# A change to a kernel

A Trainium2 kernel in Tile for eight cores. Each change is traced through the code before it is run; then its result is given, and at the end why.

## The inputs

From the reference program:

~~~python
D_MODEL = 2048
BATCH = 1
SEQ = 256
DEPTH = 1
GLA_HEADS = 4
GLA_DK = D_MODEL // 2
GLA_DV = D_MODEL
GLA_HK = GLA_DK // GLA_HEADS
GLA_HV = GLA_DV // GLA_HEADS
GLA_RANK = 16
GLA_TAU = 16.0
GLA_CHUNK = 64
FOX_HEADS = 16
FOX_HD = D_MODEL // FOX_HEADS
FOX_BLOCK = 128
FOX_W = FOX_HEADS * FOX_HD
D_FF = 4 * D_MODEL
N_MOD = 6
EPS = 1e-6
IN_SIZES = (GLA_DK, GLA_DK, GLA_DV, GLA_DV, GLA_RANK,
            FOX_W, FOX_W, FOX_W, FOX_HEADS,
            D_MODEL, D_MODEL)
D_IN = 2 * GLA_DK + 2 * GLA_DV + GLA_RANK + 3 * FOX_W + FOX_HEADS + 2 * D_MODEL
kernel_name = "hybrid_gla_fox_adaln_block"
_drawn_inputs = setup_float32
def setup_float32(seed: int = 0) -> dict:
    key = jax.random.key(0)
    ks = jax.random.split(key, 20)
    f32 = jnp.float32
    nrm = lambda k, shape, s: jax.random.normal(k, shape, f32) * s
    D = D_MODEL
    return {
        "x": nrm(ks[0], (BATCH, SEQ, D), 1.0),
        "c": nrm(ks[1], (BATCH, D), 1.0),
        "w_ada": nrm(ks[2], (DEPTH, D, N_MOD * D), 0.5 * D ** -0.5),
        "b_ada": nrm(ks[3], (DEPTH, N_MOD * D), 0.01),
        "g_norm1": 1.0 + nrm(ks[4], (DEPTH, D), 0.05),
        "w_in": nrm(ks[5], (DEPTH, D, D_IN), D ** -0.5),
        "w_gla_a_up": nrm(ks[6], (DEPTH, GLA_RANK, GLA_DK), GLA_RANK ** -0.5),
        "b_gla_a": 1.0 + nrm(ks[7], (DEPTH, GLA_DK), 0.5),
        "g_gla_out": 1.0 + nrm(ks[8], (DEPTH, GLA_HV), 0.05),
        "b_fox_f": 2.0 + nrm(ks[9], (DEPTH, FOX_HEADS), 1.0),
        "w_proj_gla": nrm(ks[10], (DEPTH, GLA_DV, D), GLA_DV ** -0.5),
        "w_proj_fox": nrm(ks[11], (DEPTH, FOX_W, D), FOX_W ** -0.5),
        "w_out": nrm(ks[12], (DEPTH, D, D), D ** -0.5),
        "g_norm2": 1.0 + nrm(ks[13], (DEPTH, D), 0.05),
        "w_ff1": nrm(ks[14], (DEPTH, D, D_FF), D ** -0.5),
        "w_ff2": nrm(ks[15], (DEPTH, D_FF, D), D_FF ** -0.5),
        "g_final": 1.0 + nrm(ks[16], (D,), 0.05),
    }
def setup_float32(seed=0):
    import zlib
    import numpy as np
    out = dict(_drawn_inputs(seed))
    spreads = {}
    factors = {'b_ada': 3.465, 'g_norm1': 4.654, 'g_gla_out': 8.0, 'g_norm2': 8.0}
    for name, (base, spread) in spreads.items():
        noise = np.random.default_rng([zlib.crc32(name.encode()), seed]).standard_normal(out[name].shape)
        drawn = base * np.exp(spread * noise) if base else spread * noise
        out[name] = __import__('jax').numpy.asarray(drawn.astype(out[name].dtype))
    for name, factor in factors.items():
        out[name] = (out[name] * factor).astype(out[name].dtype)
    return out
def setup_inputs():
    return {k: jnp.asarray(v).astype(jnp.bfloat16) for k, v in setup_float32(0).items()}
~~~

## The kernel

This version passes the check below. Lines that stand in the diff are not repeated here, as marked.

~~~python
from contextlib import ExitStack
import numpy as np
import concourse.bass as bass
from concourse import mybir
F32 = mybir.dt.float32
BF = mybir.dt.bfloat16
ALU = mybir.AluOpType
ACTF = mybir.ActivationFunctionType
AX = mybir.AxisListType
G8 = [list(range(8))]
D = 2048
S = 256
EPS = 1e-6
OFF_GQ, OFF_GK, OFF_GV, OFF_GG, OFF_GA = 0, 1024, 2048, 4096, 6144
OFF_FQ, OFF_FK, OFF_FV, OFF_FF = 6160, 8208, 10256, 12304
OFF_GATE_A, OFF_GATE_B = 12320, 14368
def input_shard_spec():
    a8 = ("core_a", "core_b", "hbm")
    a4 = ("core_a", "core_b")
    return {
        "w_gla_a_up": (None, None, a4),
        "b_gla_a": (None, a4),
        "g_gla_out": (None, "hbm"),
        "b_fox_f": (None, a8),
        "g_norm1": (None, a8),
        "g_norm2": (None, a8),
        "w_proj_gla": (None, None, a8),
        "w_proj_fox": (None, None, a8),
        "w_out": (None, None, a8),
        "w_ff1": (None, None, a8),
# ... lines 31 to 37 stand in the diff
    V, A, P, T, SP = nc.vector, nc.scalar, nc.gpsimd, nc.tensor, nc.sync
    out = outs[0][0]
    x = ins["x"][0]
    w_in = ins["w_in"][0].rearrange("(j p) n -> p j n", p=128)
# ... lines 42 to 48 stand in the diff
    def rsqrt(dst, src, n):
        A.activation(dst[:], src[:], ACTF.Ln, scale=1.0 / n, bias=eps_t[:])
        A.activation(dst[:], dst[:], ACTF.Exp, scale=-0.5)
    def sigmoid(p, name):
        s = f2(name)
        l = f2(name + "_l")
        A.activation(l[:], p[:], ACTF.Abs)
        V.tensor_scalar(s[:], p[:], 0.0, None, op0=ALU.min)
        A.activation(l[:], l[:], ACTF.Exp, scale=-1.0)
        A.activation(l[:], l[:], ACTF.Ln, bias=1.0)
        P.tensor_tensor(s[:], s[:], l[:], op=ALU.subtract)
        A.activation(s[:], s[:], ACTF.Exp)
        return s
    def w8(shape, name):
        return wp.tile(shape, BF, name=name, tag="w8")
    def f2(name, shape=(128, 2, 256)):
        return act.tile(list(shape), F32, name=name, tag="f2", bufs=8)
# ... lines 66 to 71 stand in the diff
    ob_all = cst.tile([128, 8, 512], BF, name="ob_all")
    oa_in = cst.tile([128, 512], BF, name="oa_in")
    oa_all = cst.tile([128, 8, 512], BF, name="oa_all")
    ssq_in = cst.tile([1, 256], F32, name="ssq_in")
    ssq_all = cst.tile([8, 256], F32, name="ssq_all")
    mg_in = [cst.tile([128, 256], BF, name=f"mg_in{b}") for b in range(2)]
    mg_all = [cst.tile([128, 8, 256], BF, name=f"mg_all{b}") for b in range(2)]
    xg_in = [cst.tile([128, 256], BF, name=f"xg_in{b}") for b in range(2)]
# ... lines 80 to 94 stand in the diff
        cc.wait_inc(sems[sem_i], inc, acquire=[dst[:]])
    pid = SP.partition_id()
# ... lines 97 to 179 stand in the diff
            if r // 2 == c // 2:
                pair_tab[c, r, :] = 1.0
# ... lines 182 to 260 stand in the diff
    A.activation(fab[f34, :], p_s[f34, :], ACTF.Abs, bias=bff32[f34, :])
    fmin = act.tile([34, 256], F32, name="fmin")
    V.tensor_scalar(fmin[f34, :], p_s[f34, :], bff32[f34, :], 0.0, op0=ALU.add, op1=ALU.min)
    A.activation(fab[f34, :], fab[f34, :], ACTF.Exp, scale=-1.0)
    A.activation(fab[f34, :], fab[f34, :], ACTF.Ln, bias=1.0)
    V.tensor_tensor(fmin[f34, :], fmin[f34, :], fab[f34, :], op=ALU.subtract)
    fone = act.tile([34, 256], F32, name="fone")
# ... lines 268 to 276 stand in the diff
        A.activation(la[:, b, :], p_a[:, b, :], ACTF.Abs, bias=par[:, 16 + b : 17 + b])
        V.tensor_scalar(lm[:, b, :], p_a[:, b, :], par[:, 16 + b : 17 + b], 0.0, op0=ALU.add, op1=ALU.min)
    A.activation(la[:], la[:], ACTF.Exp, scale=-1.0)
    A.activation(la[:], la[:], ACTF.Ln, bias=1.0)
    V.tensor_tensor(lm[:], lm[:], la[:], op=ALU.subtract)
    bc = f2("bc", (128, 2, 4, 64))
    bcf = bc[:].rearrange("p b c s -> p (b c s)")
    V.tensor_tensor_scan(bcf, rst[:], lm[:].rearrange("p b t -> p (b t)"), 0.0, op0=ALU.mult, op1=ALU.add)
    eb = f2("eb", (128, 512))
    enb = f2("enb", (128, 512))
    ekd = f2("ekd", (128, 8, 64))
    bc8 = bc[:].rearrange("p b c s -> p (b c) s")
    A.activation(eb[:], bcf, ACTF.Exp, scale=1.0 / 16.0)
    A.activation(enb[:], bcf, ACTF.Exp, scale=-1.0 / 16.0)
    V.tensor_tensor(ekd[:], bc8[:, :, 63:64].to_broadcast([128, 8, 64]), bc8, op=ALU.subtract)
    A.activation(ekd[:], ekd[:], ACTF.Exp, scale=1.0 / 16.0)
    etot = act.tile([128, 2, 4], F32, name="etot")
# ... lines 294 to 300 stand in the diff
    q1x = act.tile([128, 2, 64], BF, name="q1x")
    for b in range(2):
        P.tensor_scalar(q0x[:, b, 0, :], qd[:, b, 128:192], etot[:, b, 1:2], None, op0=ALU.mult)
        P.tensor_scalar(q0x[:, b, 1, :], qd[:, b, 192:256], e12[:, b : b + 1], None, op0=ALU.mult)
        P.tensor_scalar(q1x[:, b, :], qd[:, b, 192:256], etot[:, b, 2:3], None, op0=ALU.mult)
    p_gk = proj_fm(w_gk, "p_gk")
    ki = act.tile([128, 2, 256], BF, name="ki")
# ... lines 308 to 343 stand in the diff
        for i in range(3):
            T.transpose(p_pt[:, h, 128 * i : 128 * i + 128], pr[:, h, 128 * i : 128 * i + 128], ident[:])
        V.tensor_copy(prT[:, h, :], p_pt[:, h, :])
    aT = act.tile([128, 2, 256], BF, name="aT")
    P.memset(aT[:], 0.0)
    p_at = [bank([128, 256], F32, f"p_at{i}") for i in range(2)]
    for j in range(4):
        t0 = 64 * j
        dst = p_at[j // 2]
        rows = slice(64 * (j % 2), 64 * (j % 2) + 64)
        for b in range(2):
            T.matmul(dst[rows, t0 : t0 + 64], ki[:, b, t0 : t0 + 64], qd[:, b, t0 : t0 + 64], start=(b == 0), stop=(b == 1))
        if j < 3:
            for b in range(2):
                T.matmul(dst[rows, t0 + 64 : t0 + 128], kd[:, b, t0 : t0 + 64], qd[:, b, t0 + 64 : t0 + 128], start=(b == 0), stop=(b == 1))
        if j == 0:
            for b in range(2):
                T.matmul(dst[rows, 128:256], kd[:, b, 0:64], q0x[:, b, :, :].rearrange("p c s -> p (c s)"), start=(b == 0), stop=(b == 1))
        if j == 1:
            for b in range(2):
# ... lines 364 to 441 stand in the diff
        for j in range(16):
            T.matmul(p_pb[:, b, :], wpb[:, j, 128 * b : 128 * b + 128], ob_all[:, j // 2, 256 * (j % 2) : 256 * (j % 2) + 256], start=(j == 0), stop=(j == 15))
        V.tensor_tensor(t1[:, b, :], sgb[:, b, :], p_pb[:, b, :], op=ALU.mult)
    mtmp = f2("mtmp")
    for b in range(2):
        p_pa = bank([128, 256], F32, f"p_pa{b}")
        for j in range(16):
            T.matmul(p_pa[:], wpa[:, j, 128 * b : 128 * b + 128], oa_all[:, j // 2, 256 * (j % 2) : 256 * (j % 2) + 256], start=(j == 0), stop=(j == 15))
# ... lines 450 to 455 stand in the diff
        for t in range(2):
            T.transpose(p_xc[:, b, 128 * t : 128 * t + 128], xc[:, t, 128 * b : 128 * b + 128], ident[:])
    A.copy(xcT[:], p_xc[:])
# ... lines 459 to 505 stand in the diff
        rows = slice(32 * q, 32 * q + 32)
        for i in range(4):
            src, b = 2 * q + i // 2, i % 2
            T.matmul(p_fin[rows, 128 * i : 128 * i + 128], x1_all[:, src, 32 * b : 32 * b + 32], ident[:], start=(i == 0), stop=False, tile_position=(0, 32 * q))
        for t in range(2):
            T.matmul(p_fin[rows, :], selt[:, t, :], y_all[q][:, t, :], start=False, stop=(t == 1), tile_position=(0, 32 * q))
    fj = act.tile([128, 512], BF, name="fj", tag="rb")
    fs = act.tile([128, 1], F32, name="fs")
    A.activation(fj[:], p_fin[:], ACTF.Square, accum_out=fs[:])
    p_n = bank([128, 1], F32, "p_n")
    T.matmul(p_n[:], bsel[:], fs[:], start=True, stop=True)
    fr = act.tile([128, 1], F32, name="fr")
    rsqrt(fr, p_n, D)
# ... lines 519 to 525 stand in the diff
~~~

## The check

Each version is built for the chip and then run in the instruction-level simulator with its race detector on. The run must end, and the outputs must be finite and agree with the reference within bounds. A version can fail by a data race, a semaphore race, a deadlock, NaN or inf, wrong values, a read of memory that it has not written, or a refusal by the build. The simulator fills memory that was never written with NaN and refuses most reads of bytes that still belong to an earlier tile. Tile gives a tile its slot at its first write; tiles of one tag take their slots in the order in which the code first writes them, while other ready work may be reordered; a deadlock over slots is found when the kernel is built.

## Change 1, to the kernel above

~~~diff
--- before.py
+++ after.py
@@ -31,7 +31,9 @@
         "w_ff2": (None, a8, None),
     }
 def kernel(tc, ins, outs):
+    E = mybir.EngineType
     with ExitStack() as st:
+        st.enter_context(tc.manual_schedule(engines={E.PE, E.SP}))
         _body(tc, ins, outs, st)
 def _body(tc, ins, outs, st):
     nc = tc.nc
@@ -42,7 +44,7 @@
     w_ada = ins["w_ada"][0].rearrange("(p j) n -> p j n", j=16)
     cst = st.enter_context(tc.sbuf_pool(name="cst", bufs=1))
     act = st.enter_context(tc.sbuf_pool(name="act", bufs=1))
-    wp = st.enter_context(tc.sbuf_pool(name="wp", bufs=9))
+    wp = st.enter_context(tc.sbuf_pool(name="wp", bufs=10))
     ps = st.enter_context(tc.psum_pool(name="ps", bufs=8))
     eps_t = cst.tile([128, 1], F32, name="eps_t")
     V.memset(eps_t[:], EPS)
@@ -66,6 +68,8 @@
     def bank(shape, dt, name):
         return ps.tile(shape, dt, name=name, tag="bank")
     A.preload_act_table_set("natural_log_exp_and_others")
+    xn_in = cst.tile([128, 16, 32], BF, name="xn_in")
+    xn_all = cst.tile([128, 8, 512], BF, name="xn_all")
     mod_in = cst.tile([128, 4], F32, name="mod_in")
     mod_all = cst.tile([128, 8, 4], F32, name="mod_all")
     ob_in = cst.tile([128, 512], BF, name="ob_in")
@@ -80,15 +84,17 @@
     xg_all = [cst.tile([128, 8, 256], BF, name=f"xg_all{b}") for b in range(2)]
     sq2_in = cst.tile([1, 256], F32, name="sq2_in")
     sq2_all = cst.tile([8, 256], F32, name="sq2_all")
-    m2_in = cst.tile([128, 4], F32, name="m2_in")
-    m2_all = cst.tile([128, 8, 4], F32, name="m2_all")
+    s2_in = cst.tile([128, 2], F32, name="s2_in")
+    s2_all = cst.tile([128, 8, 2], F32, name="s2_all")
+    t2_in = cst.tile([128, 2], F32, name="t2_in")
+    t2_all = cst.tile([128, 8, 2], F32, name="t2_all")
     x1_in = cst.tile([128, 8, 64], BF, name="x1_in")
     x1_all = cst.tile([128, 8, 64], BF, name="x1_all")
-    y_all = [cst.tile([128, 2, 512], BF, name=f"y_all{q}") for q in range(4)]
+    y_all = [ob_all[:, 2 * q : 2 * q + 2, :] for q in range(4)]
     f_in = [cst.tile([128, 256], BF, name=f"f_in{h}") for h in range(2)]
-    f_all = [cst.tile([128, 8, 256], BF, name=f"f_all{h}") for h in range(2)]
-    shared = [mod_all, ob_all, oa_all, ssq_all, *mg_all, *xg_all, sq2_all, m2_all, x1_all, *y_all, *f_all]
-    cc = st.enter_context(tc.collective(replica_groups=G8, shared_outs=[t[:] for t in shared], sems=len(shared)))
+    f_all = [xn_all[:, 4 * h : 4 * h + 4, :].rearrange("p a (b f) -> p (a b) f", b=2) for h in range(2)]
+    shared = [mod_all, ob_all, oa_all, ssq_all, *mg_all, *xg_all, sq2_all, s2_all, x1_all, xn_all, t2_all]
+    cc = st.enter_context(tc.collective(replica_groups=G8, shared_outs=[t[:] for t in shared], sems=19))
     sems = list(cc.sems)
     def xchg(dst, src, sem_i, **kw):
         inc = cc.remote_dma_broadcast_einops(dst[:], src[:], remote_sem=sems[sem_i], **kw)
@@ -97,83 +103,112 @@
     hid = pid // 2
     cT = act.tile([128, 16], BF, name="cT")
     A.dma_start(out=cT[:], in_=ins["c"][0].rearrange("(p j) -> p j", j=16))
-    xs = w8([128, 2, D], "xs")
-    xv = x.rearrange("(t p) d -> p t d", p=128)
-    for t in range(2):
-        SP.dma_start(out=xs[:, t, :], in_=xv[:, t, :])
+    xr = act.tile([128, 512], BF, name="xr")
+    SP.dma_start(out=xr[:], in_=x.rearrange("t (q c) -> q t c", q=4)[:, bass.ds(pid * 32, 32), :])
     prow = act.tile([20, 128], BF, name="prow")
-    SP.dma_start(
-        out=prow[0:12, :],
-        in_=ins["b_ada"][0].rearrange("(h c b p) -> c h b p", h=6, c=8, p=128)[bass.ds(pid, 1)][0],
-    )
     for i, nm in enumerate(("g_norm1", "g_norm2", "b_gla_a", "g_gla_out")):
         A.dma_start(out=prow[12 + 2 * i : 14 + 2 * i, :], in_=ins[nm][0].rearrange("(b p) -> b p", p=128))
     bff = act.tile([34, 1], BF, name="bff")
-    A.dma_start(out=bff[32:34, :], in_=ins["b_fox_f"][0].rearrange("(p o) -> p o", o=1))
     aup = act.tile([16, 256], BF, name="aup")
-    A.dma_start(out=aup[:], in_=ins["w_gla_a_up"][0])
+    gsink = act.tile([1, 8], F32, name="gsink")
+    gsinkb = act.tile([1, 8], BF, name="gsinkb")
+    ngate = [0]
+    def gate(ap):
+        k = ngate[0]
+        ngate[0] += 1
+        dst = gsink if ap.dtype == F32 else gsinkb
+        SP.dma_start(out=dst[0:1, k : k + 1], in_=ap)
     wada = {}
     def load_ada(ch):
         wada[ch] = w8([128, 16, 256], f"wada{ch}")
         SP.dma_start(out=wada[ch][:], in_=w_ada[:, :, bass.ds(pid * 256 + ch * D, 256)])
     load_ada(0)
     load_ada(1)
+    SP.dma_start(
+        out=prow[0:12, :],
+        in_=ins["b_ada"][0].rearrange("(h c b p) -> c h b p", h=6, c=8, p=128)[bass.ds(pid, 1)][0],
+    )
+    A.dma_start(out=bff[32:34, :], in_=ins["b_fox_f"][0].rearrange("(p o) -> p o", o=1))
+    A.dma_start(out=aup[:], in_=ins["w_gla_a_up"][0])
+    def load_win(name, off, idx, pieces=1):
+        t = w8([128, 16, 256], name)
+        n = 16 // pieces
+        for k in range(pieces):
+            SP.dma_start(out=t[:, n * k : n * k + n, :], in_=w_in[:, n * k : n * k + n, bass.ds(idx * 256 + off, 256)])
+        return t
+    def load_nat(name, ap):
+        t = w8([128, 16, 256], name)
+        SP.dma_start(out=t[:], in_=ap)
+        return t
+    ident = cst.tile([128, 128], BF, name="ident")
+    P.memset(ident[:], 0.0)
+    P.affine_select(out=ident[:], in_=ident[:], compare_op=ALU.not_equal, fill=1.0, base=0, pattern=[[-1, 128]], channel_multiplier=1)
+    bsel = cst.tile([128, 128], F32, name="bsel")
+    P.memset(bsel[:], 0.0)
+    for k in range(4):
+        P.affine_select(out=bsel[:], in_=bsel[:], compare_op=ALU.not_equal, fill=1.0, base=-32 * k, pattern=[[0, 4], [-1, 32]], channel_multiplier=1)
+    ones_bf = cst.tile([128, 1], BF, name="ones_bf")
+    V.memset(ones_bf[:], 1.0)
+    ones8 = cst.tile([8, 128], F32, name="ones8")
+    V.memset(ones8[:], 1.0)
+    ones128 = cst.tile([128, 128], BF, name="ones128")
+    V.memset(ones128[:], 1.0)
+    rst = cst.tile([128, 512], F32, name="rst")
+    V.memset(rst[:], 1.0)
+    V.memset(rst[:].rearrange("p (c s) -> p c s", s=64)[:, :, 0:1], 0.0)
+    ce = act.tile([128, 16], F32, name="ce")
+    A.activation(ce[:], cT[:], ACTF.Exp, scale=-1.0)
+    V.tensor_scalar_add(ce[:], ce[:], 1.0)
+    V.reciprocal(ce[:], ce[:])
+    cond = act.tile([128, 16], BF, name="cond")
+    V.tensor_tensor(cond[:], ce[:], cT[:], op=ALU.mult)
+    f34 = slice(32, 34)
+    ss = act.tile([128, 1], F32, name="ss")
+    xsq = act.tile([128, 512], BF, name="xsq")
+    V.scalar_tensor_tensor(out=xsq[:], in0=xr[:], scalar=1.0, op0=ALU.mult, in1=xr[:], op1=ALU.mult, accum_out=ss[:])
+    p_n1 = bank([128, 1], F32, "p_n1")
+    T.matmul(p_n1[:], bsel[:], ss[:], start=True, stop=True)
+    rs = act.tile([128, 1], F32, name="rs")
+    rsqrt(rs, p_n1, D)
+    xnr = act.tile([128, 512], BF, name="xnr")
+    V.tensor_scalar(xnr[:], xr[:], rs[:], None, op0=ALU.mult)
+    p_xt = bank([128, 4, 128], BF, "p_xt")
+    for jj in range(4):
+        T.transpose(p_xt[:, jj, :], xnr[:, 128 * jj : 128 * jj + 128], ident[:])
+    V.tensor_copy(xn_in[:].rearrange("p (q j) t -> p q j t", q=4), p_xt[:].rearrange("p j (q t) -> p q j t", q=4))
+    xchg(xn_all, xn_in, 16, repeat="R p j t -> S p R (j t)")
+    gate(xn_in[0:1, 0, 0:1])
+    w_fq = load_win("w_fq", OFF_FQ, pid, pieces=2)
+    pp = bank([128, 32], BF, "pp")
+    T.transpose(pp[:, 0:20], prow[:], ident[0:20, 0:20])
+    par = act.tile([128, 20], F32, name="par")
+    V.tensor_copy(par[:], pp[:, 0:20])
+    def ada(ch, dst):
+        for b in range(2):
+            for j in range(16):
+                T.matmul(dst[:, b : b + 1], wada[ch][:, j, 128 * b : 128 * b + 128], cond[:, j : j + 1], start=(j == 0), stop=(j == 15))
+    def ada_late(ch):
+        p = bank([128, 2], F32, f"p_ada{ch}")
+        ada(ch, p)
+        return p
+    pm = bank([128, 4], F32, "pm")
+    ada(0, pm[:, 0:2])
+    ada(1, pm[:, 2:4])
+    mt = act.tile([128, 2], F32, name="mt")
+    V.tensor_tensor(mod_in[:, 0:2], pm[:, 0:2], par[:, 0:2], op=ALU.add)
+    V.tensor_tensor(mt[:], pm[:, 2:4], par[:, 2:4], op=ALU.add)
+    V.scalar_tensor_tensor(out=mod_in[:, 2:4], in0=mt[:], scalar=1.0, op0=ALU.add, in1=par[:, 12:14], op1=ALU.mult)
+    xchg(mod_all, mod_in, 0, repeat="R p f -> S p R f")
+    gate(mod_in[0:1, 2:3])
+    w_fk = load_win("w_fk", OFF_FK, pid)
     w_s = act.tile([128, 16, 64], BF, name="w_s")
     P.memset(w_s[:], 0.0)
     SP.dma_start(out=w_s[:, :, 0:16], in_=w_in[:, :, OFF_GA : OFF_GA + 16])
     SP.dma_start(out=w_s[:, :, 32:34], in_=w_in[:, :, bass.ds(pid * 2 + OFF_FF, 2)])
-    def load_win(name, off, idx):
-        t = w8([128, 16, 256], name)
-        SP.dma_start(out=t[:], in_=w_in[:, :, bass.ds(idx * 256 + off, 256)])
-        return t
-    xn = act.tile([128, 2, D], BF, name="xn", tag="s4a")
-    xnT = act.tile([128, 16, 256], BF, name="xnT", tag="s4b")
     w_gq = load_win("w_gq", OFF_GQ, hid)
     w_gk = load_win("w_gk", OFF_GK, hid)
-    w_fq = load_win("w_fq", OFF_FQ, pid)
-    w_fk = load_win("w_fk", OFF_FK, pid)
+    w_fv = load_win("w_fv", OFF_FV, pid)
     w_gv = load_win("w_gv", OFF_GV, pid)
-    w_fv = load_win("w_fv", OFF_FV, pid)
-    w_gg = load_win("w_gg", OFF_GG, pid)
-    w_ga = load_win("w_ga", OFF_GATE_A, pid)
-    w_gb = load_win("w_gb", OFF_GATE_B, pid)
-    for ch in range(2, 6):
-        load_ada(ch)
-    def load_nat(name, ap):
-        t = w8([128, 16, 256], name)
-        SP.dma_start(out=t[:], in_=ap)
-        return t
-    wpb = load_nat("wpb", ins["w_proj_fox"][0].rearrange("(j p) n -> p j n", p=128))
-    wpa = load_nat("wpa", ins["w_proj_gla"][0].rearrange("(j p) n -> p j n", p=128))
-    wo = load_nat("wo", ins["w_out"][0].rearrange("(j p) n -> p j n", p=128))
-    w1 = [load_nat(f"w1_{i}", ins["w_ff1"][0].rearrange("(j p) n -> p j n", p=128)[:, :, 256 * i : 256 * i + 256]) for i in range(4)]
-    w2 = []
-    for i in range(4):
-        t = w8([128, 2, D], f"w2_{i}")
-        SP.dma_start(out=t[:], in_=ins["w_ff2"][0].rearrange("(k p) n -> p k n", p=128)[:, 2 * i : 2 * i + 2, :])
-        w2.append(t)
-    xc = act.tile([128, 2, 256], BF, name="xc")
-    SP.dma_start(out=xc[:], in_=xv[:, :, bass.ds(pid * 256, 256)])
-    gfin = act.tile([128, 512], BF, name="gfin")
-    for q in range(4):
-        A.dma_start(out=gfin[32 * q : 32 * q + 32, :], in_=ins["g_final"][512 * q : 512 * q + 512].partition_broadcast(32))
-    ident = cst.tile([128, 128], BF, name="ident")
-    P.memset(ident[:], 0.0)
-    P.affine_select(out=ident[:], in_=ident[:], compare_op=ALU.not_equal, fill=1.0, base=0, pattern=[[-1, 128]], channel_multiplier=1)
-    ones_bf = cst.tile([128, 1], BF, name="ones_bf")
-    V.memset(ones_bf[:], 1.0)
-    ones8 = cst.tile([8, 128], F32, name="ones8")
-    V.memset(ones8[:], 1.0)
-    cmask = cst.tile([128, 256], F32, name="cmask")
-    P.memset(cmask[:], 0.0)
-    P.affine_select(out=cmask[:, 128:256], in_=cmask[:, 128:256], compare_op=ALU.is_ge, fill=-1e30, base=0, pattern=[[-1, 128]], channel_multiplier=1)
-    selh = cst.tile([34, 2, 128], F32, name="selh")
-    P.memset(selh[:], 0.0)
-    P.affine_select(out=selh[:], in_=selh[:], compare_op=ALU.not_equal, fill=1.0, base=-32, pattern=[[-1, 2], [0, 128]], channel_multiplier=1)
-    rst = cst.tile([128, 512], F32, name="rst")
-    V.memset(rst[:], 1.0)
-    V.memset(rst[:].rearrange("p (c s) -> p c s", s=64)[:, :, 0:1], 0.0)
-    selt = cst.tile([128, 2, 32], BF, name="selt")
     pair_tab = np.zeros((8, 8, 128), np.float32)
     for c in range(8):
         for r in range(8):
@@ -182,79 +217,56 @@
     ptab = nc.inline_tensor(pair_tab, name="pair_tab")
     pairsel = cst.tile([8, 128], F32, name="pairsel")
     SP.dma_start(out=pairsel[:], in_=ptab[bass.ds(pid, 1)][0])
+    w_gg = load_win("w_gg", OFF_GG, pid)
+    w_ga = load_win("w_ga", OFF_GATE_A, pid)
+    w_gb = load_win("w_gb", OFF_GATE_B, pid)
+    load_ada(3)
     sel_np = np.zeros((128, 64), np.float32)
     for p in range(128):
         for t in range(2):
             sel_np[p, t * 32 + 2 * (p % 16) + t] = 1.0
     stab = nc.inline_tensor(sel_np, name="sel_tab")
     self32 = cst.tile([128, 64], F32, name="self32")
-    A.dma_start(out=self32[:], in_=stab[:])
-    P.tensor_copy(selt[:].rearrange("p a b -> p (a b)"), self32[:])
-    bsel_np = np.zeros((128, 128), np.float32)
-    for p in range(128):
-        for m in range(128):
-            if p % 32 == m % 32:
-                bsel_np[p, m] = 1.0
-    btab = nc.inline_tensor(bsel_np, name="bsel_tab")
-    bsel = cst.tile([128, 128], F32, name="bsel")
-    A.dma_start(out=bsel[:], in_=btab[:])
-    ce = act.tile([128, 16], F32, name="ce")
-    A.activation(ce[:], cT[:], ACTF.Exp, scale=-1.0)
-    V.tensor_scalar_add(ce[:], ce[:], 1.0)
-    V.reciprocal(ce[:], ce[:])
-    cond = act.tile([128, 16], BF, name="cond")
-    V.tensor_tensor(cond[:], ce[:], cT[:], op=ALU.mult)
-    pp = bank([128, 32], BF, "pp")
-    T.transpose(pp[:, 0:20], prow[:], ident[0:20, 0:20])
-    par = act.tile([128, 20], F32, name="par")
-    V.tensor_copy(par[:], pp[:, 0:20])
-    ss = act.tile([128, 2], F32, name="ss")
+    SP.dma_start(out=self32[:], in_=stab[:])
+    xc = act.tile([128, 2, 256], BF, name="xc")
+    SP.dma_start(out=xc[:], in_=x.rearrange("(t p) d -> p t d", p=128)[:, :, bass.ds(pid * 256, 256)])
+    gfin = act.tile([128, 512], BF, name="gfin")
+    for q in range(4):
+        SP.dma_start(out=gfin[32 * q : 32 * q + 32, :], in_=ins["g_final"][512 * q : 512 * q + 512].partition_broadcast(32))
     hT = act.tile([128, 16, 256], BF, name="hT", tag="s8")
-    A.activation(hT[:, 0:8, :].rearrange("p a b -> p (a b)"), xs[:, 0, :], ACTF.Square, accum_out=ss[:, 0:1])
-    V.scalar_tensor_tensor(out=hT[:, 8:16, :].rearrange("p a b -> p (a b)"), in0=xs[:, 1, :], scalar=1.0, op0=ALU.mult, in1=xs[:, 1, :], op1=ALU.mult, accum_out=ss[:, 1:2])
-    rs = act.tile([128, 2], F32, name="rs")
-    rsqrt(rs, ss, D)
-    for t in range(2):
-        V.tensor_scalar(xn[:, t, :], xs[:, t, :], rs[:, t : t + 1], None, op0=ALU.mult)
-    for g in range(4):
-        pt = bank([128, 4, 256], BF, f"pt{g}")
-        for jj in range(4):
-            for t in range(2):
-                T.transpose(pt[:, jj, 128 * t : 128 * t + 128], xn[:, t, 128 * (4 * g + jj) : 128 * (4 * g + jj) + 128], ident[:])
-        if g % 2 == 0:
-            V.tensor_copy(xnT[:, 4 * g : 4 * g + 4, :], pt[:])
-        else:
-            A.copy(xnT[:, 4 * g : 4 * g + 4, :], pt[:])
-    def ada(ch, dst):
-        for b in range(2):
-            for j in range(16):
-                T.matmul(dst[:, b : b + 1], wada[ch][:, j, 128 * b : 128 * b + 128], cond[:, j : j + 1], start=(j == 0), stop=(j == 15))
-    pm = bank([128, 4], F32, "pm")
-    ada(0, pm[:, 0:2])
-    ada(1, pm[:, 2:4])
-    mt = act.tile([128, 4], F32, name="mt")
-    V.tensor_tensor(mt[:], pm[:], par[:, 0:4], op=ALU.add)
-    V.tensor_copy(mod_in[:, 0:2], mt[:, 0:2])
-    V.scalar_tensor_tensor(out=mod_in[:, 2:4], in0=mt[:, 2:4], scalar=1.0, op0=ALU.add, in1=par[:, 12:14], op1=ALU.mult)
-    xchg(mod_all, mod_in, 0, repeat="R p f -> S p R f")
+    xnv = xn_all[:].rearrange("p r (j t) -> p j r t", j=16)
     for j in range(16):
         c, b = j // 2, j % 2
+        hv = hT[:, j, :].rearrange("p (r t) -> p r t", r=8)
         if j % 3 == 2:
-            A.activation(hT[:, j, :], xnT[:, j, :], ACTF.Identity, scale=mod_all[:, c, 2 + b : 3 + b], bias=mod_all[:, c, b : b + 1])
+            A.activation(hv, xnv[:, j], ACTF.Identity, scale=mod_all[:, c, 2 + b : 3 + b], bias=mod_all[:, c, b : b + 1])
         else:
-            V.tensor_scalar(hT[:, j, :], xnT[:, j, :], mod_all[:, c, 2 + b : 3 + b], mod_all[:, c, b : b + 1], op0=ALU.mult, op1=ALU.add)
+            V.tensor_scalar(hv, xnv[:, j], mod_all[:, c, 2 + b : 3 + b], mod_all[:, c, b : b + 1], op0=ALU.mult, op1=ALU.add)
+    cmask = cst.tile([128, 256], F32, name="cmask")
+    P.memset(cmask[:], 0.0)
+    P.affine_select(out=cmask[:, 128:256], in_=cmask[:, 128:256], compare_op=ALU.is_ge, fill=-1e30, base=0, pattern=[[-1, 128]], channel_multiplier=1)
+    selh = cst.tile([34, 2, 128], F32, name="selh")
+    P.memset(selh[:], 0.0)
+    P.affine_select(out=selh[:], in_=selh[:], compare_op=ALU.not_equal, fill=1.0, base=-32, pattern=[[-1, 2], [0, 128]], channel_multiplier=1)
+    selt = cst.tile([128, 2, 32], BF, name="selt")
+    P.tensor_copy(selt[:].rearrange("p a b -> p (a b)"), self32[:])
     def proj_fm(w, name):
         p = bank([128, 2, 256], F32, name)
         for b in range(2):
             for j in range(16):
                 T.matmul(p[:, b, :], w[:, j, 128 * b : 128 * b + 128], hT[:, j, :], start=(j == 0), stop=(j == 15))
         return p
+    p_fq = proj_fm(w_fq, "p_fq")
+    fq = act.tile([128, 2, 256], BF, name="fq")
+    A.copy(fq[:], p_fq[:])
+    p_fk = proj_fm(w_fk, "p_fk")
+    fk = act.tile([128, 2, 256], BF, name="fk")
+    A.copy(fk[:], p_fk[:])
     p_s = bank([34, 256], F32, "p_s")
     for j in range(16):
         T.matmul(p_s[:], w_s[:, j, 0:34], hT[:, j, :], start=(j == 0), stop=(j == 15))
     gaT = act.tile([16, 256], BF, name="gaT")
     V.tensor_copy(gaT[:], p_s[0:16, :])
-    f34 = slice(32, 34)
     bff32 = act.tile([34, 1], F32, name="bff32")
     V.tensor_copy(bff32[f34, :], bff[f34, :])
     fab = act.tile([34, 256], F32, name="fab")
@@ -268,9 +280,34 @@
     V.memset(fone[:], 1.0)
     fcum = act.tile([34, 256], F32, name="fcum")
     V.tensor_tensor_scan(fcum[f34, :], fone[f34, :], fmin[f34, :], 0.0, op0=ALU.mult, op1=ALU.add)
+    p_gq = proj_fm(w_gq, "p_gq")
     p_a = bank([128, 2, 256], F32, "p_a")
     for b in range(2):
         T.matmul(p_a[:, b, :], aup[:, 128 * b : 128 * b + 128], gaT[:], start=True, stop=True)
+    p_cum = bank([128, 2, 256], F32, "p_cum")
+    for h in range(2):
+        T.matmul(p_cum[:, h, :], selh[f34, h, :], fcum[f34, :], start=True, stop=True)
+    fbias = act.tile([128, 2, 384], F32, name="fbias", tag="s4a")
+    for h in range(2):
+        V.tensor_tensor(fbias[:, h, 0:128], cmask[:, 128:256], p_cum[:, h, 0:128], op=ALU.subtract)
+        V.tensor_tensor(fbias[:, h, 128:384], cmask[:], p_cum[:, h, :], op=ALU.subtract)
+    sc = act.tile([128, 2, 384], F32, name="sc", tag="s4b")
+    mx = act.tile([128, 4], F32, name="mx")
+    sm = act.tile([128, 4], F32, name="sm")
+    pr = act.tile([128, 2, 384], BF, name="pr")
+    for h in range(2):
+        p_sc = bank([128, 384], F32, f"p_sc{h}")
+        T.matmul(p_sc[:, 0:128], fq[:, h, 0:128], fk[:, h, 0:128], start=True, stop=True)
+        T.matmul(p_sc[:, 128:384], fq[:, h, 128:256], fk[:, h, :], start=True, stop=True)
+        V.scalar_tensor_tensor(out=sc[:, h, :], in0=p_sc[:], scalar=128.0 ** -0.5, op0=ALU.mult, in1=fbias[:, h, :], op1=ALU.add)
+        V.tensor_reduce(out=mx[:, 2 * h : 2 * h + 1], in_=sc[:, h, 0:128], axis=AX.X, op=ALU.max)
+        V.tensor_reduce(out=mx[:, 2 * h + 1 : 2 * h + 2], in_=sc[:, h, 128:384], axis=AX.X, op=ALU.max)
+        V.tensor_scalar(mx[:, 2 * h : 2 * h + 2], mx[:, 2 * h : 2 * h + 2], -1.0, None, op0=ALU.mult)
+        A.activation(sc[:, h, 0:128], sc[:, h, 0:128], ACTF.Exp, bias=mx[:, 2 * h : 2 * h + 1], accum_out=sm[:, 2 * h : 2 * h + 1])
+        A.activation(sc[:, h, 128:384], sc[:, h, 128:384], ACTF.Exp, bias=mx[:, 2 * h + 1 : 2 * h + 2], accum_out=sm[:, 2 * h + 1 : 2 * h + 2])
+        V.reciprocal(sm[:, 2 * h : 2 * h + 2], sm[:, 2 * h : 2 * h + 2])
+        V.tensor_scalar(pr[:, h, 0:128], sc[:, h, 0:128], sm[:, 2 * h : 2 * h + 1], None, op0=ALU.mult)
+        V.tensor_scalar(pr[:, h, 128:384], sc[:, h, 128:384], sm[:, 2 * h + 1 : 2 * h + 2], None, op0=ALU.mult)
     la = f2("la")
     lm = f2("lm")
     for b in range(2):
@@ -294,7 +331,6 @@
     A.activation(etot[:], bc[:, :, :, 63], ACTF.Exp, scale=1.0 / 16.0)
     e12 = act.tile([128, 2], F32, name="e12")
     V.tensor_tensor(e12[:], etot[:, :, 1], etot[:, :, 2], op=ALU.mult)
-    p_gq = proj_fm(w_gq, "p_gq")
     qd = act.tile([128, 2, 256], BF, name="qd")
     V.scalar_tensor_tensor(out=qd[:].rearrange("p b t -> p (b t)"), in0=p_gq[:].rearrange("p b t -> p (b t)"), scalar=1.0 / 16.0, op0=ALU.mult, in1=eb[:], op1=ALU.mult)
     q0x = act.tile([128, 2, 2, 64], BF, name="q0x")
@@ -308,36 +344,17 @@
     kd = act.tile([128, 2, 256], BF, name="kd")
     V.tensor_tensor(ki[:].rearrange("p b t -> p (b t)"), p_gk[:].rearrange("p b t -> p (b t)"), enb[:], op=ALU.mult)
     V.tensor_tensor(kd[:].rearrange("p b t -> p (b t)"), p_gk[:].rearrange("p b t -> p (b t)"), ekd[:].rearrange("p c s -> p (c s)"), op=ALU.mult)
-    p_fq = proj_fm(w_fq, "p_fq")
-    fq = act.tile([128, 2, 256], BF, name="fq")
-    V.tensor_copy(fq[:], p_fq[:])
-    p_fk = proj_fm(w_fk, "p_fk")
-    fk = act.tile([128, 2, 256], BF, name="fk")
-    A.copy(fk[:], p_fk[:])
-    p_cum = bank([128, 2, 256], F32, "p_cum")
-    for h in range(2):
-        T.matmul(p_cum[:, h, :], selh[f34, h, :], fcum[f34, :], start=True, stop=True)
-    fbias = act.tile([128, 2, 384], F32, name="fbias", tag="s4a")
-    for h in range(2):
-        V.tensor_tensor(fbias[:, h, 0:128], cmask[:, 128:256], p_cum[:, h, 0:128], op=ALU.subtract)
-        V.tensor_tensor(fbias[:, h, 128:384], cmask[:], p_cum[:, h, :], op=ALU.subtract)
-    sc = act.tile([128, 2, 384], F32, name="sc", tag="s4b")
-    mx = act.tile([128, 4], F32, name="mx")
-    sm = act.tile([128, 4], F32, name="sm")
-    pr = act.tile([128, 2, 384], BF, name="pr")
-    for h in range(2):
-        p_sc = bank([128, 384], F32, f"p_sc{h}")
-        T.matmul(p_sc[:, 0:128], fq[:, h, 0:128], fk[:, h, 0:128], start=True, stop=True)
-        T.matmul(p_sc[:, 128:384], fq[:, h, 128:256], fk[:, h, :], start=True, stop=True)
-        V.scalar_tensor_tensor(out=sc[:, h, :], in0=p_sc[:], scalar=128.0 ** -0.5, op0=ALU.mult, in1=fbias[:, h, :], op1=ALU.add)
-        V.tensor_reduce(out=mx[:, 2 * h : 2 * h + 1], in_=sc[:, h, 0:128], axis=AX.X, op=ALU.max)
-        V.tensor_reduce(out=mx[:, 2 * h + 1 : 2 * h + 2], in_=sc[:, h, 128:384], axis=AX.X, op=ALU.max)
-        V.tensor_scalar(mx[:, 2 * h : 2 * h + 2], mx[:, 2 * h : 2 * h + 2], -1.0, None, op0=ALU.mult)
-        A.activation(sc[:, h, 0:128], sc[:, h, 0:128], ACTF.Exp, bias=mx[:, 2 * h : 2 * h + 1], accum_out=sm[:, 2 * h : 2 * h + 1])
-        A.activation(sc[:, h, 128:384], sc[:, h, 128:384], ACTF.Exp, bias=mx[:, 2 * h + 1 : 2 * h + 2], accum_out=sm[:, 2 * h + 1 : 2 * h + 2])
-        V.reciprocal(sm[:, 2 * h : 2 * h + 2], sm[:, 2 * h : 2 * h + 2])
-        V.tensor_scalar(pr[:, h, 0:128], sc[:, h, 0:128], sm[:, 2 * h : 2 * h + 1], None, op0=ALU.mult)
-        V.tensor_scalar(pr[:, h, 128:384], sc[:, h, 128:384], sm[:, 2 * h + 1 : 2 * h + 2], None, op0=ALU.mult)
+    vt = act.tile([128, 2, 512], BF, name="vt")
+    def values(w, lo, name):
+        for t in range(2):
+            p_v = bank([128, 256], F32, f"p_{name}{t}")
+            for j in range(16):
+                T.matmul(p_v[:], hT[:, j, 128 * t : 128 * t + 128], w[:, j, :], start=(j == 0), stop=(j == 15))
+            if t == 0:
+                V.tensor_copy(vt[:, t, lo : lo + 256], p_v[:])
+            else:
+                A.copy(vt[:, t, lo : lo + 256], p_v[:])
+    values(w_fv, 256, "fv")
     p_pt = bank([128, 2, 384], BF, "p_pt")
     prT = act.tile([128, 2, 384], BF, name="prT")
     for h in range(2):
@@ -364,78 +381,63 @@
                 T.matmul(dst[rows, 192:256], kd[:, b, 64:128], q1x[:, b, :], start=(b == 0), stop=(b == 1))
         V.tensor_copy(aT[rows, j // 2, t0:256], dst[rows, t0:256])
         P.affine_select(out=aT[rows, j // 2, t0 : t0 + 64], in_=aT[rows, j // 2, t0 : t0 + 64], compare_op=ALU.is_ge, fill=0.0, base=0, pattern=[[1, 64]], channel_multiplier=-1)
-    vt = act.tile([128, 2, 512], BF, name="vt")
-    for t in range(2):
-        p_v = bank([128, 512], F32, f"p_v{t}")
-        for j in range(16):
-            T.matmul(p_v[:, 256:512], hT[:, j, 128 * t : 128 * t + 128], w_fv[:, j, :], start=(j == 0), stop=(j == 15))
-        for j in range(16):
-            T.matmul(p_v[:, 0:256], hT[:, j, 128 * t : 128 * t + 128], w_gv[:, j, :], start=(j == 0), stop=(j == 15))
-        if t == 0:
-            V.tensor_copy(vt[:, t, :], p_v[:])
-        else:
-            A.copy(vt[:, t, :], p_v[:])
+    values(w_gv, 0, "gv")
     p_ob = bank([128, 2, 256], F32, "p_ob")
     for h in range(2):
         T.matmul(p_ob[:, h, :], vt[:, 0, 256 + 128 * h : 384 + 128 * h], prT[:, h, 0:256], start=True, stop=False)
         T.matmul(p_ob[:, h, 128:256], vt[:, 1, 256 + 128 * h : 384 + 128 * h], prT[:, h, 256:384], start=False, stop=True)
     V.tensor_copy(ob_in[:], p_ob[:].rearrange("p b t -> p (b t)"))
     xchg(ob_all, ob_in, 1, repeat="R p f -> S p R f")
+    p_gg = proj_fm(w_gg, "p_gg")
     p_oa = bank([128, 2, 256], F32, "p_oa")
     for b in range(2):
         T.matmul(p_oa[:, b, :], vt[:, 0, 128 * b : 128 * b + 128], aT[:, 0, :], start=True, stop=False)
         T.matmul(p_oa[:, b, 128:256], vt[:, 1, 128 * b : 128 * b + 128], aT[:, 1, 128:256], start=False, stop=True)
+    osq = act.tile([128, 2, 256], BF, name="osq", tag="osq")
+    A.activation(osq[:], p_oa[:], ACTF.Square)
     oaf = f2("oaf")
     V.tensor_copy(oaf[:], p_oa[:])
-    osq = act.tile([128, 2, 256], BF, name="osq", tag="osq")
-    A.activation(osq[:], p_oa[:], ACTF.Square)
-    p_ss = bank([1, 256], F32, "p_ss")
-    for b in range(2):
-        T.matmul(p_ss[:], ones_bf[:], osq[:, b, :], start=(b == 0), stop=(b == 1))
-    V.tensor_copy(ssq_in[:], p_ss[:])
-    xchg(ssq_all, ssq_in, 3, repeat="R p f -> S (R p) f")
-    p_gg = proj_fm(w_gg, "p_gg")
     sgg = sigmoid(p_gg, "sgg")
     u1 = f2("u1")
     V.scalar_tensor_tensor(out=u1[:], in0=sgg[:], scalar=1.0, op0=ALU.mult, in1=p_gg[:], op1=ALU.mult)
     for b in range(2):
         V.tensor_scalar(u1[:, b, :], u1[:, b, :], par[:, 18 + b : 19 + b], None, op0=ALU.mult)
     V.tensor_tensor(oaf[:], oaf[:], u1[:], op=ALU.mult)
-    p_rb = bank([128, 256], F32, "p_rb")
-    T.matmul(p_rb[:], pairsel[:], ssq_all[:], start=True, stop=True)
-    rb = act.tile([128, 256], F32, name="rb", tag="rb")
-    rsqrt(rb, p_rb, 512.0)
-    V.tensor_tensor(oa_in[:].rearrange("p (b t) -> p b t", b=2), oaf[:], rb[:].unsqueeze(1).to_broadcast([128, 2, 256]), op=ALU.mult)
-    xchg(oa_all, oa_in, 2, repeat="R p f -> S p R f")
-    p_ga = proj_fm(w_ga, "p_ga")
+    p_ga = bank([128, 2, 256], F32, "p_ga")
+    for b in range(2):
+        for j in range(16):
+            T.matmul(p_ga[:, b, :], w_ga[:, j, 128 * b : 128 * b + 128], hT[:, j, :], start=(j == 0), stop=(j == 15))
+        if b == 0:
+            p_ss = bank([1, 256], F32, "p_ss")
+            for bb in range(2):
+                T.matmul(p_ss[:], ones_bf[:], osq[:, bb, :], start=(bb == 0), stop=(bb == 1))
+            V.tensor_copy(ssq_in[:], p_ss[:])
+            xchg(ssq_all, ssq_in, 3, repeat="R p f -> S (R p) f")
+    gate(ssq_in[0:1, 0:1])
+    wpb = load_nat("wpb", ins["w_proj_fox"][0].rearrange("(j p) n -> p j n", p=128))
+    wpa = load_nat("wpa", ins["w_proj_gla"][0].rearrange("(j p) n -> p j n", p=128))
     sga = sigmoid(p_ga, "sga")
-    p_gb = proj_fm(w_gb, "p_gb")
+    p_gb = bank([128, 2, 256], F32, "p_gb")
+    for b in range(2):
+        for j in range(16):
+            T.matmul(p_gb[:, b, :], w_gb[:, j, 128 * b : 128 * b + 128], hT[:, j, :], start=(j == 0), stop=(j == 15))
+        if b == 0:
+            p_rb = bank([128, 256], F32, "p_rb")
+            T.matmul(p_rb[:], pairsel[:], ssq_all[:], start=True, stop=True)
+            rb = act.tile([128, 256], F32, name="rb", tag="rb")
+            rsqrt(rb, p_rb, 512.0)
+            V.tensor_tensor(oa_in[:].rearrange("p (b t) -> p b t", b=2), oaf[:], rb[:].unsqueeze(1).to_broadcast([128, 2, 256]), op=ALU.mult)
+            xchg(oa_all, oa_in, 2, repeat="R p f -> S p R f")
+    gate(oa_in[0:1, 0:1])
+    load_ada(2)
+    load_ada(4)
+    wo = load_nat("wo", ins["w_out"][0].rearrange("(j p) n -> p j n", p=128))
     sgb = sigmoid(p_gb, "sgb")
-    pm2 = bank([128, 8], F32, "pm2")
-    for ch in range(2, 6):
-        ada(ch, pm2[:, 2 * ch - 4 : 2 * ch - 2])
-    m2t = act.tile([128, 8], F32, name="m2t")
-    V.tensor_tensor(m2t[:], pm2[:], par[:, 4:12], op=ALU.add)
-    g1h = act.tile([128, 2], F32, name="g1h")
-    V.tensor_copy(g1h[:], m2t[:, 0:2])
-    a2 = act.tile([128, 2], F32, name="a2")
-    V.scalar_tensor_tensor(out=a2[:], in0=m2t[:, 4:6], scalar=1.0, op0=ALU.add, in1=par[:, 14:16], op1=ALU.mult)
-    V.tensor_copy(m2_in[:, 0:2], m2t[:, 2:4])
-    V.tensor_copy(m2_in[:, 2:4], m2t[:, 6:8])
-    xchg(m2_all, m2_in, 9, repeat="R p f -> S p R f")
+    pm3 = ada_late(3)
+    V.tensor_tensor(s2_in[:], pm3[:], par[:, 6:8], op=ALU.add)
+    xchg(s2_all, s2_in, 9, repeat="R p f -> S p R f")
     sh2 = act.tile([128, 8, 2], BF, name="sh2")
-    V.tensor_copy(sh2[:], m2_all[:, :, 0:2])
-    ones128 = cst.tile([128, 128], BF, name="ones128")
-    V.memset(ones128[:], 1.0)
-    g2b = act.tile([128, D], BF, name="g2b", tag="s4a")
-    for q in range(4):
-        p_g2 = bank([128, 512], F32, f"p_g2{q}")
-        g2d = act.tile([128, 4, 128], BF, name=f"g2d{q}", tag="g2d", bufs=2)
-        for i in range(4):
-            j = 4 * q + i
-            P.tensor_scalar(g2d[:, i, :], ident[:], m2_all[:, j // 2, 2 + j % 2 : 3 + j % 2], None, op0=ALU.mult)
-        T.matmul(p_g2[:], ones128[:], g2d[:].rearrange("p a b -> p (a b)"), start=True, stop=True)
-        A.copy(g2b[:, 512 * q : 512 * q + 512], p_g2[:])
+    V.tensor_copy(sh2[:], s2_all[:])
     p_pb = bank([128, 2, 256], F32, "p_pb")
     t1 = f2("t1")
     for b in range(2):
@@ -450,6 +452,18 @@
         V.tensor_tensor(mtmp[:, b, :], sga[:, b, :], p_pa[:], op=ALU.mult)
         V.tensor_tensor(mg_in[b][:], mtmp[:, b, :], t1[:, b, :], op=ALU.add)
         xchg(mg_all[b], mg_in[b], 4 + b, repeat="R p f -> S p R f")
+    w1src = ins["w_ff1"][0].rearrange("(j p) n -> p j n", p=128)
+    w1 = []
+    gate(mg_in[1][0:1, 0:1])
+    w1.append(load_nat("w1_0", w1src[:, :, 0:256]))
+    pm2 = ada_late(2)
+    g1h = act.tile([128, 2], F32, name="g1h")
+    V.tensor_tensor(g1h[:], pm2[:], par[:, 4:6], op=ALU.add)
+    pm4 = ada_late(4)
+    a2t = act.tile([128, 2], F32, name="a2t")
+    V.tensor_tensor(a2t[:], pm4[:], par[:, 8:10], op=ALU.add)
+    a2 = act.tile([128, 2], F32, name="a2")
+    V.scalar_tensor_tensor(out=a2[:], in0=a2t[:], scalar=1.0, op0=ALU.add, in1=par[:, 14:16], op1=ALU.mult)
     xcT = f2("xcT")
     p_xc = bank([128, 2, 256], BF, "p_xc")
     for b in range(2):
@@ -459,47 +473,76 @@
     x1f = f2("x1f")
     x1sq = act.tile([128, 2, 256], BF, name="x1sq", tag="osq")
     p_q2 = bank([1, 256], F32, "p_q2")
-    for b in range(2):
-        p_o = bank([128, 256], F32, f"p_o{b}")
-        for i, (hb, c) in enumerate([(hb, c) for hb in range(2) for c in range(8)]):
-            T.matmul(p_o[:], wo[:, 2 * c + hb, 128 * b : 128 * b + 128], mg_all[hb][:, c, :], start=(i == 0), stop=(i == 15))
-        V.scalar_tensor_tensor(out=x1f[:, b, :], in0=p_o[:], scalar=g1h[:, b : b + 1], op0=ALU.mult, in1=xcT[:, b, :], op1=ALU.add)
+    p_o = [bank([128, 256], F32, f"p_o{b}") for b in range(2)]
+    for hb in range(2):
+        for b in range(2):
+            for c in range(8):
+                T.matmul(p_o[b][:], wo[:, 2 * c + hb, 128 * b : 128 * b + 128], mg_all[hb][:, c, :], start=(hb == 0 and c == 0), stop=(hb == 1 and c == 7))
+    for b in range(2):
+        V.scalar_tensor_tensor(out=x1f[:, b, :], in0=p_o[b][:], scalar=g1h[:, b : b + 1], op0=ALU.mult, in1=xcT[:, b, :], op1=ALU.add)
         V.tensor_scalar(xg_in[b][:], x1f[:, b, :], a2[:, b : b + 1], None, op0=ALU.mult)
         A.activation(x1sq[:, b, :], x1f[:, b, :], ACTF.Square)
+        xchg(xg_all[b], xg_in[b], 6 + b, repeat="R p f -> S p R f")
+    for b in range(2):
         P.tensor_copy(x1_in[:, :, 32 * b : 32 * b + 32], x1f[:, b, :].rearrange("p (r t) -> p r t", r=8))
-        xchg(xg_all[b], xg_in[b], 6 + b, repeat="R p f -> S p R f")
-    for b in range(2):
         T.matmul(p_q2[:], ones_bf[:], x1sq[:, b, :], start=(b == 0), stop=(b == 1))
     A.copy(sq2_in[:], p_q2[:])
     xchg(sq2_all, sq2_in, 8, repeat="R p f -> S (R p) f")
     xchg(x1_all, x1_in, 10, rearrange="R p S f -> S p R f")
-    p_r2 = bank([128, 256], F32, "p_r2")
-    T.matmul(p_r2[:], ones8[:], sq2_all[:], start=True, stop=True)
-    r2 = act.tile([128, 256], F32, name="r2")
-    rsqrt(r2, p_r2, D)
+    gate(xg_in[1][0:1, 0:1])
+    for i in range(1, 4):
+        w1.append(load_nat(f"w1_{i}", w1src[:, :, 256 * i : 256 * i + 256]))
+    load_ada(5)
+    w2src = ins["w_ff2"][0].rearrange("(k p) n -> p k n", p=128)
+    w2 = []
+    for q in range(4):
+        t = w8([128, 8, 512], f"w2_{q}")
+        SP.dma_start(out=t[:], in_=w2src[:, :, 512 * q : 512 * q + 512])
+        w2.append(t)
     actT = act.tile([128, 8, 256], BF, name="actT", tag="s4b")
     u2 = act.tile([128, 8], F32, name="u2")
+    r2 = act.tile([128, 256], F32, name="r2")
+    order = [(hb, c) for hb in range(2) for c in range(8)]
     for f in range(8):
         p_f = bank([128, 257], F32, f"p_f{f}")
         wt = w1[f // 2]
         fo = 128 * (f % 2)
-        order = [(hb, c) for hb in range(2) for c in range(8)]
         for i, (hb, c) in enumerate(order):
             T.matmul(p_f[:, 0:256], wt[:, 2 * c + hb, fo : fo + 128], xg_all[hb][:, c, :], start=(i == 0), stop=(i == 15))
         for i, (hb, c) in enumerate(order):
             T.matmul(p_f[:, 256:257], wt[:, 2 * c + hb, fo : fo + 128], sh2[:, c, hb : hb + 1], start=(i == 0), stop=(i == 15))
+        if f == 0:
+            p_r2 = bank([128, 256], F32, "p_r2")
+            T.matmul(p_r2[:], ones8[:], sq2_all[:], start=True, stop=True)
+            rsqrt(r2, p_r2, D)
         tf = act.tile([128, 256], F32, name=f"tf{f}", tag="tf", bufs=2)
         A.copy(u2[:, f : f + 1], p_f[:, 256:257])
         V.tensor_tensor(tf[:], p_f[:, 0:256], r2[:], op=ALU.mult)
         A.activation(tf[:], tf[:], ACTF.Relu, bias=u2[:, f : f + 1])
         A.activation(actT[:, f, :], tf[:], ACTF.Square)
+    pm5 = ada_late(5)
+    V.tensor_tensor(t2_in[:], pm5[:], par[:, 10:12], op=ALU.add)
+    xchg(t2_all, t2_in, 17, repeat="R p f -> S p R f")
+    g2b = act.tile([128, D], BF, name="g2b", tag="s4a")
+    g2d = []
+    for q in range(4):
+        g2d.append(act.tile([128, 4, 128], BF, name=f"g2d{q}", tag="g2d", bufs=2))
+        for i in range(4):
+            j = 4 * q + i
+            P.tensor_scalar(g2d[q][:, i, :], ident[:], t2_all[:, j // 2, j % 2 : j % 2 + 1], None, op0=ALU.mult)
     y_in8 = act.tile([128, 4, 2, 512], BF, name="y_in8", tag="s8")
     for q in range(4):
+        p_y = []
         for t in range(2):
-            p_y = bank([128, 512], F32, f"p_y{q}{t}")
+            p_y.append(bank([128, 512], F32, f"p_y{q}{t}"))
             for k in range(8):
-                T.matmul(p_y[:], actT[:, k, t::2], w2[k // 2][:, k % 2, 512 * q : 512 * q + 512], start=(k == 0), stop=(k == 7))
-            V.tensor_tensor(y_in8[:, q, t, :], p_y[:], g2b[:, 512 * q : 512 * q + 512], op=ALU.mult)
+                T.matmul(p_y[t][:], actT[:, k, t::2], w2[q][:, k, :], start=(k == 0), stop=(k == 7))
+            if t == 0:
+                p_g2 = bank([128, 512], F32, f"p_g2{q}")
+                T.matmul(p_g2[:], ones128[:], g2d[q][:].rearrange("p a b -> p (a b)"), start=True, stop=True)
+                A.copy(g2b[:, 512 * q : 512 * q + 512], p_g2[:])
+        for t in range(2):
+            V.tensor_tensor(y_in8[:, q, t, :], p_y[t][:], g2b[:, 512 * q : 512 * q + 512], op=ALU.mult)
         xchg(y_all[q], y_in8[:, q, :, :], 11 + q, rearrange="R (S a) t c -> S (R a) t c")
     p_fin = bank([128, 512], F32, "p_fin")
     for q in range(4):
@@ -519,7 +562,7 @@
     ov = out.rearrange("(r t) (q h c) -> h q t r c", r=8, q=4, h=2)
     for h in range(2):
         V.scalar_tensor_tensor(out=f_in[h][:], in0=p_fin[:, 256 * h : 256 * h + 256], scalar=fr[:], op0=ALU.mult, in1=gfin[:, 256 * h : 256 * h + 256], op1=ALU.mult)
-        xchg(f_all[h], f_in[h], 15 + h, repeat="R p f -> S p R f")
+        xchg(f_all[h], f_in[h], 15 if h == 0 else 18, repeat="R p f -> S p R f")
     for h in range(2):
         for q in range(4):
             (SP if q % 2 == 0 else A).dma_start(out=ov[h][q], in_=f_all[h][32 * q : 32 * q + 32, :, :])
~~~

### Trace

1. The diff, hunk by hunk.
   - `manual_schedule(engines={E.PE, E.SP})` fixes the order of two queues. `wp` goes from 9 to 10 slots.
   - `xn_in` and `xn_all` are new. `m2_*` splits into `s2_*` and `t2_*`. `y_all` becomes views of `ob_all` and `f_all` views of `xn_all`. `sems=19`.
   - Norm 1 is sharded: `xr`, `xnr`, `p_xt`, exchange 16. Gates copy one element on SP. `bsel` is built on P, and loads are reordered.
   - `hT` is built from `xn_all`. The projections, the softmax block and `values` move.
   - `p_ga` and `p_gb` have `p_ss` and `p_rb` in their middles. `ada_late` takes chunks 2 to 5 one by one.
   - `p_o` becomes a list, `w2` is cut by columns, `g2b` is formed inside the y loop, and the last exchange uses semaphore 18.

2. Semaphores. Old list: 1+1+1+1+2+2+1+1+1+4+2 = 17. New indices: 0; 1, 2, 3; 4, 5; 6, 7; 8; 9; 10; 11 to 14; 15; 16; 17; 18. That is 19 distinct indices, the largest 18, each used by one exchange. No wait can be met by another exchange's increment.

3. Sharded norm, layout. `xr` takes `x` as [4, 32, 512], 128 rows in all, so row 32q+t holds token 32·pid+t, columns 512q to 512q+511. The unchanged `prow` load likewise feeds [6, 2, 128] into 12 rows.
   - `bsel`: for k = 1 the select value is p - 32 - (m mod 32). It is zero at p = 32 + m mod 32, where the fill is 1. Four trips give 1 wherever p%32 == m%32, the same as the removed table.
   - `p_n1` therefore sums the four quarter rows of a token, and `n` is D = 2048.
   - `p_xt[:, jj, 32q+t]` holds feature 512q+128jj+p, and `xn_in` block 4q+jj is that feature block.
   - `xn_all[p, R, (j t)]` read as `p j r t` gives token 32r+t. For j = 15, c = 7 and b = 1, which match `mod_all[:, 7, 3:4]` and `[:, 7, 1:2]`. All 256 columns of `hT[:, j]` are written.

4. Could `y_all` in `ob_all` be overwritten by a peer while this core still reads fox data? The last reader is `T.matmul(p_pb[:, b, :], ... ob_all...)`. Then come `t1`, `mtmp`, `mg_in[b]` and the send on 4+b. A peer's y needs `actT`, then `xg_all`, then `p_o`, which reads both `mg_all[hb]` for all c in 0..7, this core's part included. So every peer's y write follows this core's reads through a received exchange.

5. `f_all` in `xn_all`: [128, 4, 512] becomes [128, 8, 256], halves 0:4 and 4:8, disjoint. The readers of `xn_all` are the 16 `hT` instructions. Every send from `ob_in` on depends on all of `hT`, and a peer's f follows y from all cores. The parents, `ob_all` and `xn_all`, are in `shared`. This closes through the data chain, not through queue order.

6. Slots of `w8`, 10 of them, in write order: wada0, wada1, w_fq, w_fk, w_gq, w_gk, w_fv, w_gv, w_gg, w_ga fill them.
   - `w_gb` takes wada0's slot and wada3 takes wada1's. Both are freed by `pm`, which on PE precedes everything using `w_fq`.
   - wpb and wpa take w_fq and w_fk. wada2 and wada4 take w_gq and w_gk. wo takes w_fv, w1_0 takes w_gv.
   - w1_1 to w1_3 take w_gg, w_ga, w_gb. wada5 takes wada3. w2_0 to w2_3 take wpb, wpa, wada2, wada4.
   - Does any freeing matmul sit behind a matmul that needs the later load? For w1_1, `p_gg` precedes `p_f2`. For wada5, `ada_late(3)` precedes `p_pb`. For w2_3, `ada_late(4)` precedes `p_o`. None does.

7. Gates on the ordered SP queue. Each waits for a buffer; does that buffer need a later SP load?
   - `xn_in` needs only `xr`, loaded first. `mod_in` needs wada0, wada1 and `prow`, all earlier.
   - `ssq_in` follows half of `p_ga` on PE; w_ga is earlier. `oa_in` needs `pairsel` and w_gb, both earlier.
   - `mg_in[1]` needs wpb, wpa, and wada3 for PE to pass `ada_late(3)`. `xg_in[1]` needs wo, wada2, wada4 and `xc`.
   - Six gates fill columns 0 to 5 of 8, with F32 and BF destinations chosen by dtype. All close.

8. PSUM, 8 slots, PE in code order. `p_gq` is held until `eb`, which needs `p_a`, the next matmul. At `p_sc1` the worst live set is `p_s`, `p_gq`, `p_a`, `p_cum`, `p_sc0`, `p_sc1`: six. In the y loop, `p_y[0]`, `p_g2` and `p_y[1]` are live, with no later PE work needed to free them. `p_o[0]` and `p_o[1]` interleave, but are separate tiles. The Trainium skill's PSUM page says a second open start in one bank and quadrant clears the first group's bits; here `p_ss`, `p_rb` and `p_g2` each have their own bank, so no partial sum is lost.

9. `g2d` has 2 slots and four tiles written before the matmuls in the code. P's write of `g2d[2]` waits for `p_g2[0]`, which on PE follows only `p_y` of q = 0, t = 0 and needs `g2d[0]`. `g2d[3]` waits for `p_g2[1]`, which needs `g2d[1]`. No cycle, even if P also issues sends, since `t2` was sent before.

10. Other values. `par` columns: chunk 2 uses 4:6, 3 uses 6:8, 4 uses 8:10, 5 uses 10:12, matching the old slices of `m2t`. `w2[q][:, k, :]` is row block k, columns 512q on, equal to the old `w2[k // 2][:, k % 2, ...]`. `hb` outermost in `p_o` keeps 16 terms, start at (0,0), stop at (1,7).

11. Operand legality. The P instructions touch SBUF only, `bsel`, `ident`, `selt` and `g2d` among them. The skill's PSUM page bars GpSimd from PSUM, and no new line breaks that. `V.scalar_tensor_tensor` on `mt` has SBUF inputs, and the adds on `pm` have one PSUM input. `pid` is read only on SP queues. The `bsel` select passes a flat 128-column operand with a 4×32 pattern; the element counts agree.

12. Space. `wp` +8 KiB, `xn` +9, `xr`, `xsq` and `xnr` +3; `y_all` -8, `f_all` -8, `s4a` and `s4b` -4 each. The net falls. The f2 tag needs at most about six live tiles of 8.

13. Weighed: no fault survives. The riskiest access is a peer's y write into `ob_all`, closed by `p_o` reading both `mg_all` halves from every core. The remaining doubt is in the ordered queues and the flat select operand. The forecast is a pass.

Verdict before the run: it passes the check (chance of passing: 82 in 100).

### Result

The version passed the check.

## Why change 1 passed

A near version was refused by the build:

~~~text
ValueError: Not enough space for pool "wp" with 72 kb per partition, max_allocated=0 in MemoryType.SB. There was 69.28125 kb per partition left
Pool allocated at kernel.py:58
~~~

From that version to this one:

~~~diff
--- before.py
+++ after.py
@@ -45,5 +45,5 @@
     cst = st.enter_context(tc.sbuf_pool(name="cst", bufs=1))
     act = st.enter_context(tc.sbuf_pool(name="act", bufs=1))
-    wp = st.enter_context(tc.sbuf_pool(name="wp", bufs=9))
+    wp = st.enter_context(tc.sbuf_pool(name="wp", bufs=10))
     ps = st.enter_context(tc.psum_pool(name="ps", bufs=8))
     eps_t = cst.tile([128, 1], F32, name="eps_t")
@@ -91,9 +91,9 @@
     x1_in = cst.tile([128, 8, 64], BF, name="x1_in")
     x1_all = cst.tile([128, 8, 64], BF, name="x1_all")
-    y_all = [cst.tile([128, 2, 512], BF, name=f"y_all{q}") for q in range(4)]
+    y_all = [ob_all[:, 2 * q : 2 * q + 2, :] for q in range(4)]
     f_in = [cst.tile([128, 256], BF, name=f"f_in{h}") for h in range(2)]
-    f_all = [cst.tile([128, 8, 256], BF, name=f"f_all{h}") for h in range(2)]
-    shared = [mod_all, ob_all, oa_all, ssq_all, *mg_all, *xg_all, sq2_all, s2_all, x1_all, *y_all, *f_all, xn_all, t2_all]
-    cc = st.enter_context(tc.collective(replica_groups=G8, shared_outs=[t[:] for t in shared], sems=len(shared)))
+    f_all = [xn_all[:, 4 * h : 4 * h + 4, :].rearrange("p a (b f) -> p (a b) f", b=2) for h in range(2)]
+    shared = [mod_all, ob_all, oa_all, ssq_all, *mg_all, *xg_all, sq2_all, s2_all, x1_all, xn_all, t2_all]
+    cc = st.enter_context(tc.collective(replica_groups=G8, shared_outs=[t[:] for t in shared], sems=19))
     sems = list(cc.sems)
     def xchg(dst, src, sem_i, **kw):
~~~

It could most easily have broken on SBUF space. The near version, with `bufs=9`, was refused: "pool "wp" with 72 kb per partition" and 69.28125 kb left. That rule comes from the message.

Its own `y_all` tiles took 4 × 2 × 512 × 2 B = 8 KiB and its `f_all` tiles 2 × 8 × 256 × 2 B = 8 KiB. Making them views returns 16 KiB, so about 85.28 kb is left for the 10 × 8 = 80 kb that `bufs=10` asks, with about 5.28 kb over. `sems=19` becomes explicit because `shared` now lists 13 buffers, while indices run to 18.

The views open a second risk: a peer's push of y or f into bytes still being read.
- `ob_all`: its last reader is `p_pb`, whose product `t1` enters `mg_in[b]`. Every core's `p_o` reads both `mg_all[hb]` from all eight cores before it can send y.
- `xn_all`: it is read only to make `hT`. A core sends f only after y from all cores, and each y lies behind every core's `mg_in`, hence behind its `hT`.

Both orders come from the code, with the settled rule that an acquired buffer's later reads wait for the count. The pass agrees with them.

The trace in hindsight. The forecast was right. Steps 4 and 5 decided the aliasing, step 12 the space. Its listed terms sum to +8 + 9 + 3 − 8 − 8 − 4 − 4 = −4 KiB, so "The net falls" holds; the message adds the absolute figure, about 5.28 kb spare.

Step 5 is false in "Every send from `ob_in` on depends on all of `hT`": `s2_in` is `pm3` plus `par[:, 6:8]` and `t2_in` is `pm5` plus `par[:, 10:12]`, neither computed from `hT`. The closing survives, since y and f do depend on it.

Step 8 wrongly counts `p_s` as live at `p_sc1`. Its readers are `gaT`, `fab` and `fmin`; `gaT` feeds `p_a` and the other two feed `p_cum` through `fcum`, and both matmuls precede `p_sc1` on PE. At most five of the listed banks are live there, which leaves the step's conclusion standing.

The pass settles the doubts left in step 13, the ordered queues and the flat select operand, for the build and the simulator. A chip was not run.

To carry over. When exchange buffers become views of an earlier exchange's buffer to make room for another pool slot, add the bytes returned against the slot's bytes, and trace from each old reader on every core to the peers' later push.
